# A change to a kernel

A Trainium2 kernel in raw Bass. Each change is traced through the code before it is run; then its result is given, and at the end why.

## The inputs

From the reference program:

~~~python
D_MODEL = 1024
BATCH = 1
SEQ = 512
DEPTH = 1
CHUNK = 64
GMLP_BLOCK = 128
GMLP_WIDTH = D_MODEL
GMLP_GROUPS = 8
GMLP_GROUP_DIM = GMLP_WIDTH // GMLP_GROUPS
MLSTM_HEADS = 4
MLSTM_HEAD_DIM = 256
MLSTM_WIDTH = MLSTM_HEADS * MLSTM_HEAD_DIM
CONV_K = 4
FFN_DIM = 4 * D_MODEL
EPS = 1e-6
OFF_U = 0
OFF_V = OFF_U + GMLP_WIDTH
OFF_Q = OFF_V + GMLP_WIDTH
OFF_K = OFF_Q + MLSTM_WIDTH
OFF_MV = OFF_K + MLSTM_WIDTH
OFF_O = OFF_MV + MLSTM_WIDTH
OFF_I = OFF_O + MLSTM_WIDTH
OFF_F = OFF_I + MLSTM_HEADS
OFF_GA = OFF_F + MLSTM_HEADS
OFF_GB = OFF_GA + D_MODEL
IN_COLS = OFF_GB + D_MODEL
_first_inputs = first_inputs
_narrow_inputs = first_inputs
DEPTH_2 = 2
HEAD_DIM = 64
A_HEADS = 4
DILATED_PATTERNS = ((128, 1), (512, 4), (2048, 16))
WIN_BLOCK = 64
B_HEADS = 8
MLA_Q_LORA = 384
MLA_KV_LORA = 256
MLA_NOPE = 64
MLA_ROPE = 32
MLA_V = 64
ROPE_THETA = 10000.0
C_HEADS = 4
DIFF_QK = 32
DIFF_V = 64
D_FF = 2816
QUERY_BLOCK = 128
NEG_INF = -1e30
def setup_inputs(seed=0):
    out = dict(first_inputs(seed))
    for name, value in second_inputs(seed + 1).items():
        if name != "x":
            out[name + "_2"] = value
    return out
def setup_inputs(seed=0):
    import zlib
    import numpy as np
    out = dict(_drawn_inputs(seed))
    spreads = {}
    factors = {'conv_b': 6.487,
     'ffn1_norm_2': 8.0,
     'mix_norm_2': 8.0,
     'mla_q_norm_2': 8.0,
     'mla_w_uq_2': 5.788,
     'mla_kv_norm_2': 8.0,
     'diff_lambda_q1_2': 8.0,
     'diff_lambda_k1_2': 8.0,
     'diff_lambda_q2_2': 8.0,
     'diff_lambda_k2_2': 8.0,
     'diff_head_norm_2': 41.789,
     'ffn2_norm_2': 8.0,
     'final_norm_2': 8.061}
    for name, (base, spread) in spreads.items():
        noise = np.random.default_rng([zlib.crc32(name.encode()), seed]).standard_normal(out[name].shape)
        drawn = base * np.exp(spread * noise) if base else spread * noise
        out[name] = __import__('jax').numpy.asarray(drawn.astype(out[name].dtype))
    for name, factor in factors.items():
        out[name] = (out[name] * factor).astype(out[name].dtype)
    return out
~~~

## The kernel

This version passes the check below. Parts that the changes do not touch are left out, as marked.

~~~python
import math
from contextlib import ExitStack
import numpy as np
import concourse.bass as bass
from concourse import mybir
F32 = mybir.dt.float32
I32 = mybir.dt.int32
ACT = mybir.ActivationFunctionType
ALU = mybir.AluOpType
AX_X = mybir.AxisListType.X
P = 128
S = 512
ST = S // P
D = 1024
DT = D // P
EPS = 1e-6
TWO_PI = 2.0 * math.pi
HEADS = 4
HEAD_DIM = 256
VT = HEAD_DIM // P
GROUPS = 8
CONV_K = 4
FF_TILES = 4 * D // P
LAYERS = 2
F_TILES = 2816 // P
A_HEADS, B_HEADS, C_HEADS = 4, 8, 4
NOPE, ROPE = 64, 32
Q_TILES, KV_TILES = 3, 2
SCALE_A = 64.0**-0.5
SCALE_B = (NOPE + ROPE) ** -0.5
# ... lines 31 to 39 left out
def each(name, n, first=0):
# ... lines 41 to 58 left out
HALF = S // 2
F_HALF = F_TILES // 2
F_ORDER = [f for q in range(F_HALF) for f in (q, q + F_HALF)]
UP_QUADS, DOWN_QUADS = [[0, 1, 2, 3]], [[0, 1, 2, 3], [4, 5, 6, 7], [8, 9, 10]]
FF_HALF = FF_TILES // 2
FF_QUADS = [list(range(4 * n, 4 * n + 4)) for n in range(FF_HALF // 4)]
DOWN_PAIRS = DT // 2
# ... lines 66 to 71 stand in the diff
    phases += [("ff1", 0, FF_HALF, UP_QUADS), ("ff2", 0, DOWN_PAIRS, FF_QUADS)]
    for layer in range(LAYERS):
        phases += [("up_a", layer, F_TILES, UP_QUADS), ("down_a", layer, DOWN_PAIRS, DOWN_QUADS),
                   ("in", layer, IN_PAIRS, UP_QUADS), ("out2", layer, DOWN_PAIRS, UP_QUADS),
                   ("up_b", layer, F_TILES, UP_QUADS), ("down_b", layer, DOWN_PAIRS, DOWN_QUADS)]
    for name, layer, n, groups in phases:
# ... lines 78 to 81 left out
SEVENS, SEVEN_CHUNKS = seven_order()
SEVEN_AT = {x: n for n, x in enumerate(SEVENS)}
SEVEN_CHUNK_AT = {x[:3]: n for n, x in enumerate(SEVEN_CHUNKS)}
def half_turns():
    halves = []
    for n, (name, _, pair) in enumerate(SEVENS):
        last = halves[-1] if n else 0
# ... lines 89 to 91 left out
def half_of(number):
    return HALVES[number]
# ... lines 94 to 99 left out
SQUARE_COUNTS = [(("n2", 0), DT), (("a", 0), 2 * DT)]
for _y in range(LAYERS):
    SQUARE_COUNTS += [(("m", _y), DT), (("q", _y), 3), (("kv", _y), 2), (("b", _y), DT), (("a", _y + 1), DT)]
SQUARES = {x: sum(n for _, n in SQUARE_COUNTS[:at]) for at, (x, _) in enumerate(SQUARE_COUNTS)}
def starts(first, second):
    at, found = 0, {}
# ... lines 106 to 112 left out
    found, counts, at = {}, {}, 0
    for name, n in TILES_1 + TILES_2:
        for _ in range(n):
# ... lines 116 to 125 left out
COL1 = starts(COLS_1, [])
# ... lines 127 to 130 left out
N_COLS = N_COLS_1 + LAYERS * N_COLS_2
# ... lines 132 to 138 left out
OUT_ROWS = [0, 1, 3, 4, 2, 6, 7, 5]
# ... lines 140 to 156 left out
    for layer in range(LAYERS):
# ... lines 158 to 170 left out
TURN = turn_uses()
TURN_BANKS = (4, 5, 7)
TURN_READS = {at: (engine, n) for at, engine, n in TURN.values()}
Q_IN, KV_IN, PE_IN, QC_IN, KC_IN, QA_IN, KA_IN = 0, 3, 5, 6, 8, 10, 12
def build(nc: bass.Bass, A: dict, out: bass.AP):
    with ExitStack() as ctx:
        names = {}
        def sb(name, shape, dtype=F32):
            return ctx.enter_context(nc.sbuf_tensor(name, shape, dtype))
        def sem(name):
            if name not in names:
                names[name] = ctx.enter_context(nc.semaphore(name))
            return names[name]
        h = sb("h", [P, DT, S])
        xn = sb("xn", [P, DT, S])
        ring = sb("ring", [P, RING, SLOT_UNITS * UNIT])
        cols = sb("cols", [P, N_COLS])
# ... lines 188 to 192 left out
        ps = ctx.enter_context(nc.psum_tensor("ps", [P, 8, S], F32))
        ident, swap, ones = consts[:, IDENT, :], consts[:, SWAP, :], consts[:, ONES, :]
        def part(at, tiles, width=S):
# ... lines 196 to 227 left out
        ssq = sb("ssq", [P, S])
        nrm = sb("nrm", [P, 3, ST])
# ... lines 230 to 235 left out
        square_of = part(27392, 2)
        gate_w = arena[:, 26624:27392].rearrange("p (b s) -> p b s", b=3)
        gate_out = arena[:, 14336:15104].rearrange("p (b s) -> p b s", b=3)
        up_w = sb("up_w", [P, 1, S])
# ... lines 240 to 279 left out
        def gate_of(number):
            if SEVENS[number][0] == "out2":
                return gate_out
            return gate1 if number < FIRST_PAIRS else gate_w
# ... lines 284 to 304 left out
        def evacuated_count(name, t, layer=0):
# ... lines 306 to 309 left out
        def bank_ap(name, t, layer=0):
# ... lines 311 to 346 left out
        def pe_product(pe, name, moving, layer=0, ready=None, between=None, late=None):
            K, upc, total, per = SHAPES[name]
            per_chunks = per * K // upc
            def body(it, places):
# ... lines 351 to 354 left out
                for group in order:
                    for u, k in group:
# ... lines 357 to 361 left out
                        if ready is not None and u == 0:
                            pe.wait_ge(*ready(k))
                        slot = chunk(name, unit // upc, it, per_chunks, layer)[0]
                        w = ring[:, slot, (unit % upc) * UNIT:(unit % upc + 1) * UNIT]
                        mm = nc.tensor.matmul(bank_ap(name, u), w, moving(k), start=(k == 0), stop=(k == K - 1))
                        if (unit + 1) % upc == 0:
                            mm.then_inc(sem(f"used{slot}"), 1)
                        elif k == K - 1:
                            mm.then_inc(sem(f"{name}_tile"), 1)
# ... lines 371 to 373 left out
        def pe_token_product(pe, name, half, tile_base, layer=0, between=None):
            for c in range(2):
                wait_chunk(pe, name, 2 * half + c, layer=layer)
            for st in range(ST):
                wait_bank(pe, name, tile_base + st, layer=layer)
                for k in range(DT):
                    slot = chunk(name, 2 * half + k // 4, 0, 0, layer)[0]
                    w = ring[:, slot, (k % 4) * S:(k % 4 + 1) * S]
                    mm = nc.tensor.matmul(bank_ap(name, tile_base + st, layer), xn[:, k, st * P:(st + 1) * P], w,
                                          start=(k == 0), stop=(k == DT - 1))
                    if st == ST - 1 and k % 4 == 3:
                        mm.then_inc(sem(f"used{slot}"), 1)
                    elif k == DT - 1:
                        mm.then_inc(sem(f"{name}_tile"), 1)
                if between is not None:
                    between(st)
        def wait_token_tile(eng, name, half, st, layer=0, halves=2):
            if st == ST - 1:
                slot, before = chunk(name, 2 * half + 1, 0, 0, layer)
                eng.wait_ge(sem(f"used{slot}"), before + 1)
            else:
                eng.wait_ge(sem(f"{name}_tile"), 3 * half + st + 1 + layer * 3 * halves)
        N_LAST = 1
# ... lines 397 to 402 stand in the diff
        def dve_add_square(dve, q, slot_buf, into=None):
            total = ssq[:, :] if into is None else into
            dve.wait_ge(sem("sq_made"), q + 1)
            nc.vector.tensor_tensor(total, total, slot_buf, ALU.add).then_inc(sem("sq_added"), 1)
            dve.drain()
        def pe_busy(bank, n):
            for _ in range(n):
                nc.tensor.matmul(ps[:, bank, :], ones, consts[:, 0:4, :], start=True, stop=True)
        def pe_norm(pe, n, last_square):
            pe_busy(5, 3)
            pe_norm_sums(pe, last_square)
            pe_busy(5, 2)
            pe_norm_scale(pe, n)
        def pe_norm_sums(pe, last_square):
            pe.wait_ge(sem("sq_added"), last_square)
            for st in range(ST):
                mm = nc.tensor.matmul(ps[:, 7, st:st + 1], ssq[:, st * P:(st + 1) * P], ones[:, 0:1],
                                      start=True, stop=True)
            mm.then_inc(sem("nrm_sum"), 1)
        def pe_norm_scale(pe, n):
            pe.wait_ge(sem("nrm_diag"), n + 1)
            nc.tensor.matmul(ps[:, 6, :], ones, ssq[:, :], start=True, stop=True).then_inc(sem("nrm_scale"), 1)
        def dve_norm(dve, n, width):
            dve.wait_ge(sem("nrm_sum"), n + 1)
            nc.vector.tensor_scalar(nrm[:, 0, :], ps[:, 7, 0:ST], 1.0 / width, EPS, ALU.mult, ALU.add)
            dve.drain()
            nc.vector.reciprocal(nrm[:, 1, :], nrm[:, 0, :]).then_inc(sem("nrm_recip"), 1)
            dve.wait_ge(sem("nrm_root"), n + 1)
            for st in range(ST):
                last = nc.vector.tensor_scalar(ssq[:, st * P:(st + 1) * P], ident, nrm[:, 2, st:st + 1], None,
                                               ALU.mult)
            last.then_inc(sem("nrm_diag"), 1)
            dve.wait_ge(sem("nrm_scale"), n + 1)
            nc.vector.memset(ssq[:, :], 0.0)
            dve.drain()
        def act_norm(act, n):
            act.wait_ge(sem("nrm_recip"), n + 1)
            nc.scalar.activation(nrm[:, 2, :], nrm[:, 1, :], ACT.Sqrt).then_inc(sem("nrm_root"), 1)
        def scaled(dve, dst, src, gain, name):
            nc.vector.scalar_tensor_tensor(dst, src, gain, ps[:, 6, :], ALU.mult, ALU.mult)\
                .then_inc(sem(name), 1)
        block = ctx.enter_context(nc.Block())
        @block.sync
        def _(sp):
            def load_one(name, src, units, total, layer):
                for c in range(total):
                    slot, before = chunk(name, c, 0, 0, layer)
                    wait(sp, f"used{slot}", before)
                    nc.sync.dma_start(ring[:, slot, 0:units * UNIT], src[layer * total + c, :, :])\
                        .then_inc(sem(f"landed{slot}"), 16)
            def load_down(name, src, layer):
                for c in range(3 * DOWN_PAIRS):
                    slot, before = chunk(name, c, 0, 0, layer)
                    cols_c = 4 * len(DOWN_QUADS[c % 3]) * UNIT
                    wait(sp, f"used{slot}", before)
# ... lines 458 to 461 left out
            for name, c in ORDER_1:
                slot, before = chunk(name, c, 0, 0, 0)
                wait(sp, f"used{slot}", before)
                src = A["w_ada"][DT * int(name[3]) + c, :, :] if name.startswith("ada") else A["w_" + name][c, :, :]
                nc.sync.dma_start(ring[:, slot, :], src).then_inc(sem(f"landed{slot}"), 16)
            for layer in range(LAYERS):
                load_one("up_a", A["w_up_a"], 16, 22, layer)
                load_down("down_a", A["w_down_a"], layer)
                load_one("in", A["w_in2"], 16, 7, layer)
                load_one("in_v", A["w_in_v"], 16, 2, layer)
                load_one("uq", A["w_uq"], 9, 2, layer)
                load_one("ukv", A["w_ukv"], 16, 1, layer)
# ... lines 474 to 482 stand in the diff
            nc.gpsimd.dma_start(c_row, A["c_row"]).then_inc(sem("in_c"), 16)
            nc.gpsimd.dma_start(cols[:, :], A["cols"]).then_inc(sem("in_cols"), 16)
            nc.gpsimd.dma_start(wif[:, :, :], A["w_if"]).then_inc(sem("in_gates"), 16)
            nc.gpsimd.dma_start(gate_b[:, :], A["gate_b"]).then_inc(sem("in_gates"), 16)
# ... lines 487 to 526 left out
            pool.wait_ge(sem("xg"), DT)
            nc.gpsimd.dma_start(pos_i, A["pos"]).then_inc(sem("in_pos"), 16)
            for layer in range(LAYERS):
                pool.wait_ge(sem("xg"), DT * (3 * layer + 2))
                for tiles in (q_b, k_b):
                    nc.gpsimd.memset(tiles[96:128, 0:B_HEADS:2, :], 0.0).then_inc(sem("zeros"), 1)
                    nc.gpsimd.memset(tiles[0:32, 1:B_HEADS:2, :], 0.0).then_inc(sem("zeros"), 1)
# ... lines 534 to 554 left out
        @block.tensor
        def _(pe):
            pe.wait_ge(sem("in_consts"), 16)
            for t in range(DT):
                if t == 0:
                    pe_busy(4, 5)
# ... lines 561 to 570 stand in the diff
                read = ahead(bank0) if ahead is not None else {}
                for n, quads in enumerate(groups):
# ... lines 573 to 578 stand in the diff
                    if by_quads:
                        places = [(product, i) for i in range(len(quads)) for product in order]
                    for product, i in places:
                        at, half = homes[product]
                        out_ap = ps[:, bank0 + at, half * HALF:(half + 1) * HALF]
                        place = {"a": 0, "e": 1, "g": 3}.get(product)
                        if place is not None:
                            w = ring[:, slot, place * width + i * UNIT:place * width + (i + 1) * UNIT]
                        else:
                            j = {"d": 0, "b": 1, "c": 2, "f": 3}[product]
                            w = sums_of(chunk_number + n)[:, j * width + i * UNIT:j * width + (i + 1) * UNIT]
                            if waits or number < FIRST_PAIRS and i == 0:
                                pe.wait_ge(*summed(chunk_number + n, product))
                            waits = False
                        if ready is not None:
                            pe.wait_ge(*ready(product, quads[i]))
                        if at in read:
                            pe.wait_ge(*read.pop(at))
                        mm = nc.tensor.matmul(out_ap, w, operand(product, quads[i]), start=at not in opened,
                                              stop=last_chunk and i == len(quads) - 1, skip_group_check=True)
# ... lines 599 to 604 stand in the diff
                return {"a": xn[:, q, 0:HALF], "e": xn[:, q + 4, 0:HALF], "f": xn[:, q + 4, HALF:S],
                        "d": x1_t[:, 0, q, :], "c": x1_t[:, 1, q, :], "b": x1_t[:, 2, q, :],
                        "g": x1_t[:, 3, q, :]}[product]
            pe_busy(4, 4)
            pe.wait_ge(sem("in_gates"), 32)
# ... lines 610 to 614 left out
            for k in range(DT):
# ... lines 616 to 618 left out
                mm = nc.tensor.matmul(ps[0:36, 5, :], wif[:, k, :], xn[:, k, :], start=(k == 0), stop=(k == DT - 1))
            mm.then_inc(sem("gates_made"), 1)
# ... lines 621 to 628 left out
            pe.wait_ge(sem("pair_taken"), SEVEN_AT["u", 0, 2] + 1)
            for g in range(GROUPS):
                wait_bank(pe, "mix", g)
                pe.wait_ge(sem("v_normed"), ST)
                for nb in range(ST):
                    mm = nc.tensor.matmul(bank_ap("mix", g)[:, nb * P:(nb + 1) * P], v_tok[:, nb, g * P:(g + 1) * P],
                                          ws_t[:, g, :], start=True, stop=True)
                mm.then_inc(sem("mix_tile"), 1)
# ... lines 637 to 647 left out
            pe.wait_ge(sem("pair_taken"), FIRST_PAIRS - 1)
            def spread_rows(st):
                if st == 1:
                    pe.wait_ge(sem("rows_ready"), 1)
                    pe.wait_ge(sem("pair_taken"), FIRST_PAIRS)
# ... lines 653 to 655 left out
                    mm.then_inc(sem("a_cols"), 1)
# ... lines 657 to 707 left out
            def row_sums(*names):
                def put(bank0, read):
                    for name, layer, at, source in names:
                        e = ROW_AT[name, layer]
                        pe.wait_ge(sem("sq_added"), SQUARES[name if name != "s1" else "a", layer] + at)
                        nc.tensor.matmul(row_bank_ap(name, layer), ones, source, start=True, stop=True)\
                            .then_inc(sem("row_sum"), 1)
                        read[row_bank(name, layer) - bank0] = (sem("row_read"), e + 1)
# ... lines 716 to 719 left out
            def ff1_ready(product, quad):
                if product in "aef":
                    return sem("xn2"), 2 * quad + (1 if product == "a" else 2)
                return sem("xn2_sums"), quad + 1
            def first_up_ready(product, quad):
                if product in "aef":
                    return sem("xg"), 2 * quad + (1 if product == "a" else 2)
                return sem("xg0_sums"), {"d": 1, "c": 2, "b": 3, "g": 4}[product]
            def operand_ready(idx):
                def ready(product, quad):
                    if product in "aef":
                        return sem("xg"), DT * idx + 2 * quad + (1 if product == "a" else 2)
# ... lines 732 to 746 left out
            def out2_operand(product, q):
                low, high = mixed[OUT_ROWS[q]], mixed[OUT_ROWS[q + 4]]
                return {"a": low[:, 0:HALF], "e": high[:, 0:HALF], "f": high[:, HALF:S], "d": low[:, HALF:S],
                        "c": out_t(0, q), "b": out_t(1, q), "g": out_t(2, q)}[product]
            def down_operand(product, q):
                return {"a": hid2[:, q, 0:HALF], "e": hid2[:, q + F_HALF, 0:HALF], "f": hid2[:, q + F_HALF, HALF:S],
                        "d": hid2[:, q, HALF:S], "c": hid_t[:, 0, q, :], "b": hid_t[:, 1, q, :],
                        "g": hid_t[:, 2, q, :]}[product]
            for p in range(FF_HALF):
                seven("ff1", 0, p, UP_QUADS, ff1_operand, ff1_ready if p == 0 else None,
                      "aefcdbg" if p == 0 else "aebdgcf", by_quads=p == 0)
# ... lines 758 to 763 stand in the diff
                    if p == 0 and idx == 0:
                        seven(name, layer, p, UP_QUADS, up_operand, first_up_ready, "aefdcbg")
                    elif p == 0:
                        seven(name, layer, p, UP_QUADS, up_operand, operand_ready(idx), "aefdcbg", by_quads=True)
                    elif p == 1 and idx == 0:
                        seven(name, layer, p, UP_QUADS, up_operand, None, "ebdgcaf",
                              ahead=row_sums(("s1", 0, 2 * DT, ssq[:, :]), ("a", 0, 2 * DT, rs[:, :])))
                    elif p == 1:
                        seven(name, layer, p, UP_QUADS, up_operand, None, "ebdgcaf",
                              ahead=row_sums((tag, layer, DT, ssq[:, :])))
                    else:
# ... lines 775 to 780 stand in the diff
            for layer in range(LAYERS):
                ffn("a", 3 * layer, layer)
                def turn_keys(bank0):
                    pe.wait_ge(sem("projected"), 14 * layer + PE_IN + 1)
                    nc.tensor.matmul(ps[:, bank0 + 3, :], swap, proj[:, PE_IN, :], start=True, stop=True)\
# ... lines 786 to 794 left out
                for p in range(IN_PAIRS):
                    if p == 0:
                        seven("in", layer, p, UP_QUADS, up_operand, operand_ready(3 * layer + 1), "aefdcbg", by_quads=True)
                    elif p in (1, 3, 4, 5):
                        ahead = {1: row_sums(("m", layer, DT, ssq[:, :])), 3: row_sums(("q", layer, 3, ssq[:, :])),
# ... lines 800 to 803 left out
                pe.wait_ge(sem("pair_taken"), SEVEN_AT["in", layer, IN_PAIRS - 1])
                pe_token_product(pe, "in_v", 0, 0, layer)
                pe.wait_ge(sem("pair_taken"), SEVEN_AT["in", layer, IN_PAIRS - 1] + 1)
# ... lines 807 to 812 left out
                for t in range(4):
                    wait_bank(pe, "uk", t, layer=layer)
                    for k in range(KV_TILES):
                        w = ring[:, slot, (t * KV_TILES + k) * UNIT:(t * KV_TILES + k + 1) * UNIT]
                        mm = nc.tensor.matmul(bank_ap("uk", t), w, proj[:, KV_IN + k, :], start=(k == 0),
                                              stop=(k == KV_TILES - 1))
                    mm.then_inc(sem("uk_tile"), 1)
                for t in range(ST):
                    wait_bank(pe, "uv", t, layer=layer)
                    for k in range(KV_TILES):
                        w = ring[:, slot, (8 + 4 * k) * UNIT:(12 + 4 * k) * UNIT]
                        mm = nc.tensor.matmul(bank_ap("uv", t), proj[:, KV_IN + k, t * P:(t + 1) * P], w,
                                              start=(k == 0), stop=(k == KV_TILES - 1))
                    mm.then_inc(sem("uv_tile" if t < ST - 1 else f"used{slot}"), 1)
                def scores(n):
# ... lines 828 to 851 left out
                    mm.then_inc(sem("scores"), 1)
                def turn(n):
                    kind, _, i = step(n)
                    for u in ((i % 2,) if kind == "C" else (0, 1)):
# ... lines 856 to 861 left out
                        for kt in range(ST):
                            mm = nc.tensor.transpose(turn_bank((layer, "turn", n, u))[:, kt * P:(kt + 1) * P],
                                                     prob(unit)[:, kt * P:(kt + 1) * P], ident)
                        mm.then_inc(sem("turned"), 1)
                def weigh(j):
# ... lines 867 to 870 left out
                    for kt in range(ST):
                        for u in range(2):
# ... lines 873 to 878 left out
                            mm = nc.tensor.matmul(ps[64 * u:64 * u + 64, 6, :], v, probs_t[2 * (j % 2) + u][:, kt, :],
                                                  start=(kt == 0), stop=(kt == ST - 1))
                    mm.then_inc(sem("weighed"), 1)
                    pe.wait_ge(sem("inverted"), 8 * layer + j + 1)
                    wait_turn_bank(pe, (layer, "norm", j))
                    for i in range(ST):
                        for u in range(2):
                            mm = nc.tensor.matmul(turn_bank((layer, "norm", j))[64 * u:64 * u + 64, i * P:(i + 1) * P],
                                                  inv_p[:, j % 2, u, i:i + 1].to_broadcast([P, 64]), ident,
                                                  start=True, stop=True)
                    mm.then_inc(sem("turned"), 1)
# ... lines 890 to 894 left out
                for n in range(ATT_STEPS + 7):
# ... lines 896 to 899 left out
                    if pair_ending(n - 4) is not None:
                        weigh(pair_ending(n - 4))
                    if head_pair(n - 7) is not None:
                        head_sums(head_pair(n - 7))
                for p in range(DOWN_PAIRS):
                    seven("out2", layer, p, UP_QUADS, out2_operand,
# ... lines 906 to 913 stand in the diff
                act.wait_ge(sem("pair_a"), number + 1)
                wait(act, "pair_taken", number)
                nc.scalar.activation(gate_of(number)[:, 2, :], ps[:, 4 * half_of(number) + 3, 0:HALF], ACT.Copy)\
                    .then_inc(sem("first_taken"), 1)
            def first_pairs(name, places, function, used=None):
                n = dict(FIRST_PRODUCTS)[name]
                for p in range(n):
                    number = SEVEN_AT[name, 0, p]
                    take_first(number)
                    act.wait_ge(sem("pair_taken"), number + 1)
                    if used is not None:
                        wait(act, used, 2 * p - 2)
                    made = (gate1[:, 0:2, :].rearrange("p o s -> p (o s)"), up_w[:, 0, :])
                    for i in range(2):
                        nc.scalar.activation(places(2 * p + i), made[i], function).then_inc(sem("first_read"), 1)
# ... lines 929 to 937 left out
            nc.scalar.activation(rs[:, :], rs[:, :], ACT.Exp, scale=-0.5).then_inc(sem("first_root"), 1)
            for k in range(DT):
                act.wait_ge(sem("gain_col"), k + 1)
                act.wait_ge(sem("normed"), k + 1)
                nc.scalar.activation(xn[:, k, :], xn[:, k, :], ACT.Identity, bias=mod[:, k:k + 1],
                                     scale=gain1[:, k:k + 1]).then_inc(sem("xn1"), 1)
# ... lines 944 to 947 left out
            act.wait_ge(sem("lam_dots"), 2 * LAYERS)
            nc.scalar.activation(lam_s[:, :], lam_s[:, :], ACT.Exp).then_inc(sem("lam_exp"), 1)
            act.wait_ge(sem("m_rows"), 1)
            nc.scalar.activation(rows[:, 5, :], rows[:, 5, :], ACT.Exp, scale=-1.0).then_inc(sem("rows_ready"), 1)
            for half in range(2):
                for st in range(ST):
                    t = ST * half + st
                    wait_token_tile(act, "v", half, st)
# ... lines 956 to 958 left out
            nc.scalar.activation(nrm[:, 2, :], nrm[:, 1, :], ACT.Sqrt).then_inc(sem("v_root"), 1)
# ... lines 960 to 973 left out
            for half in range(2):
                for st in range(ST):
# ... lines 976 to 983 left out
                    for n in SPREADS[st] if half == 0 else ():
# ... lines 985 to 989 left out
                        last.then_inc(sem("spread_read"), 1)
# ... lines 991 to 996 left out
            for hd in range(HEADS):
                for v in range(VT):
                    act.wait_ge(sem("cell_values"), VT * hd + v + 1)
                    nc.scalar.activation(tmp[:, (VT * hd + v) % 4, :], ps[:, 4 + v, :], ACT.Square).then_inc(sem("cell_sq"), 1)
                act.wait_ge(sem("cell_sums"), hd + 1)
                nc.scalar.activation(neg_m[:, hd, :], ps[:, 6, :], ACT.Square, scale=EPS**0.5).then_inc(sem("cell_floor"), 1)
# ... lines 1003 to 1014 left out
            def gained(tiles, gain):
                for u in tiles:
                    nc.scalar.activation(xn[:, u, :], h[:, u, :], ACT.Copy, scale=gain(u)).then_inc(sem("xg"), 1)
            for p in range(DOWN_PAIRS):
# ... lines 1019 to 1021 left out
                if p == 3:
                    act.wait_ge(sem("sq_added"), SQUARES["a", 0] + 12)
                act.wait_ge(sem("h_made"), 2 * p + 2)
                gained((p, p + 4), lambda u: gain_a[:, u:u + 1])
                for i, u in enumerate((p, p + 4)):
                    at = SQUARES["a", 0] + 4 * p + 2 * i
                    first, second = (xn[:, 3, :], xn[:, 7, :]) if p < 3 else (square_of[:, 0, :], square_of[:, 1, :])
# ... lines 1029 to 1033 left out
            def ffn(tag, layer, gain):
                at = 2 * layer + (tag == "b")
                for p in range(F_TILES):
                    take_first(SEVEN_AT["up_" + tag, layer, p])
                    if p == 0:
                        root(tag, layer, rs[:, :])
                        if at == 0:
                            nc.scalar.activation(rq, rq, ACT.Sqrt).then_inc(sem("row_root"), 1)
                    act.wait_ge(sem("gate_scaled"), at * F_TILES + p + 1)
                    nc.scalar.activation(gate_w[:, 0:2, :], gate_w[:, 0:2, :], ACT.Silu).then_inc(sem("gated"), 1)
                    if at == 0 and p in (14, 18):
                        n = p // 4 - 3
                        act.wait_ge(sem("angles"), n + 1)
                        tab = (cos_t, sin_t)[n]
# ... lines 1048 to 1057 stand in the diff
                at = N_COLS_1 + layer * N_COLS_2 + COL2[name]
                return lambda u: cols[:, at + u:at + u + 1]
            for layer in range(LAYERS):
                ffn("a", layer, gain_of("mix", layer))
                def square_in(name, t):
                    act.wait_ge(sem("projected"), 14 * layer + t + 1)
                    q = SQUARES[name, layer] + t - (KV_IN if name == "kv" else Q_IN)
# ... lines 1065 to 1085 left out
                for t in range(6):
                    wait_tile(act, "uq", t, 0, layer)
                    if t > 1:
                        hd = 2 * t - 4
                        nc.scalar.activation(q_b[0:64, hd, :], bank_ap("uq", t)[0:64], ACT.Copy, scale=SCALE_B)
                        last = nc.scalar.activation(q_b[64:128, hd + 1, :], bank_ap("uq", t)[64:128], ACT.Copy,
                                                    scale=SCALE_B)
                    else:
                        last = nc.scalar.activation(qr[:, t, :], bank_ap("uq", t), ACT.Copy, scale=SCALE_B)
                    last.then_inc(evacuated("uq", t), 1)
# ... lines 1096 to 1100 left out
                for t in range(ST):
# ... lines 1102 to 1106 left out
                    nc.scalar.activation(v_b[:, t, :], bank_ap("uv", t), ACT.Copy).then_inc(evacuated("uv", t), 1)
# ... lines 1108 to 1137 left out
                def head_root(c):
                    wait_turned(act, (layer, "head", c))
                    nc.scalar.activation(head_tmp[:, 1, :], turn_bank((layer, "head", c)), ACT.Ln, bias=eps_col,
                                         scale=1.0 / 64).then_inc(sem("turns_act"), 1)
# ... lines 1142 to 1144 left out
                for n in range(ATT_STEPS + 8):
# ... lines 1146 to 1151 left out
                    if head_pair(n - 6) is not None:
                        head_square(head_pair(n - 6))
                    if head_pair(n - 7) is not None:
                        head_root(head_pair(n - 7))
                for p in range(DOWN_PAIRS):
                    take_first(SEVEN_AT["out2", layer, p])
                    act.wait_ge(sem("h_mixed"), 8 * layer + 2 * p + 2)
# ... lines 1159 to 1166 stand in the diff
            def ada_chunk(g, k):
                slot, before = chunk(f"ada{g}", k, 0, 0, 0)
                dve.wait_ge(sem(f"landed{slot}"), 16 * before + 16)
                for n, t in enumerate(ADA_TILES[DT * g + k]):
                    w = ring[:, slot, n * D:(n + 1) * D]
                    b_ada = COL1["b_ada"] + t
                    last = nc.vector.tensor_tensor_reduce(w, w, c_row, 1.0, cols[:, b_ada:b_ada + 1], ALU.mult, ALU.add,
                                                          mod[:, t:t + 1])
                last.then_inc(sem(f"used{slot}"), 1)
                dve.drain()
            def next_sums(chunk_number):
                name, layer, c, quads = SEVEN_CHUNKS[chunk_number]
# ... lines 1179 to 1191 left out
            def wait_used(chunk_number):
                name, layer, c, _ = SEVEN_CHUNKS[chunk_number]
                slot, before = chunk(name, c, 0, 0, layer)
                dve.wait_ge(sem(f"used{slot}"), before + 1)
            def two(ap):
                return ap.rearrange("p (o s) -> p o s", o=1).to_broadcast([P, 2, HALF])
            def take_pair_of_tiles(number):
                bank0 = 4 * half_of(number)
                halves = ps[:, bank0:bank0 + 4, :].rearrange("p b (o s) -> p (b o) s", o=2)
                name, layer, pair = SEVENS[number]
                groups = {"ff2": 4, "down_a": 3, "down_b": 3}.get(name, 1)
                wait_used(SEVEN_CHUNK_AT[name, layer, (pair + 1) * groups - 1])
                dve.wait_ge(sem("first_taken"), number + 1)
                gate = gate_of(number)
                nc.vector.tensor_tensor(gate[:, 0:3:2, :], two(gate[:, 2, :]), halves[:, 0:2, :], ALU.add)
                dve.drain()
                nc.vector.tensor_tensor(gate[:, 1:3, :], two(gate[:, 2, :]), halves[:, 3:5, :], ALU.add)
                dve.drain()
                nc.vector.tensor_tensor(up_w[:, 0, :].rearrange("p (o s) -> p o s", o=2), two(gate[:, 2, :]),
# ... lines 1211 to 1216 stand in the diff
                take_pair_of_tiles(SEVEN_AT[name, 0, p])
                dve.drain()
            nc.vector.memset(eps_col, EPS).then_inc(sem("eps_set"), 1)
            dve.wait_ge(sem("in_cols"), 16)
            dve.wait_ge(sem("c_act"), 1)
            norm1 = COL1["norm1"]
# ... lines 1223 to 1462 left out
            nc.vector.tensor_tensor(gain_a, final1, cols[:, N_COLS_1 + COL2["ffn_a"]:N_COLS_1 + COL2["ffn_a"] + DT],
                                    ALU.mult).then_inc(sem("gain_made"), 1)
# ... lines 1465 to 1473 left out
                        .then_inc(sem("h_made"), 1)
# ... lines 1475 to 1477 left out
                    dve.wait_ge(sem("xg"), DT)
# ... lines 1479 to 1521 left out
                dve.wait_ge(sem("xg"), DT * idx + 2 * q + 2)
# ... lines 1523 to 1578 left out
            def ffn(tag, layer, idx):
# ... lines 1580 to 1613 left out
                        tables(p)
                down0 = chunk0 + F_TILES
                follows = {"a": ("in", layer, 0), "b": ("up_a", layer + 1, 0)}[tag] in SEVEN_CHUNK_AT
                for p in range(DOWN_PAIRS):
                    last = p == DOWN_PAIRS - 1
# ... lines 1619 to 1624 stand in the diff
                    nc.vector.tensor_tensor(h[:, p + 4, :], h[:, p + 4, :], up_w[:, 0, :], ALU.add).then_inc(sem("h_made"), 1)
                    if follows:
                        quad_sums(idx, p)
                        if last:
                            next_sums(down0 + 3 * p + 4)
                    base = SQUARES[("m", layer) if tag == "a" else ("a", layer + 1)]
                    for i in range(2):
                        dve_add_square(dve, base + 2 * p + i, square_of[:, i, :])
            for layer in range(LAYERS):
# ... lines 1634 to 1644 left out
                for p in range(IN_PAIRS):
                    number = SEVEN_AT["in", layer, p]
# ... lines 1647 to 1770 left out
                for p in range(DOWN_PAIRS):
                    take_pair_of_tiles(SEVEN_AT["out2", layer, p])
                    dve.drain()
                    made = gate_out[:, 0:2, :].rearrange("p o s -> p (o s)")
                    nc.vector.tensor_tensor(h[:, p, :], h[:, p, :], made, ALU.add).then_inc(sem("h_mixed"), 1)
                    nc.vector.tensor_tensor(h[:, p + 4, :], h[:, p + 4, :], up_w[:, 0, :], ALU.add)\
                        .then_inc(sem("h_mixed"), 1)
                    if p < DOWN_PAIRS - 1:
                        next_sums(out0 + p + 2)
                    quad_sums(3 * layer + 2, p)
                    if p == DOWN_PAIRS - 1:
                        next_sums(out0 + p + 2)
# ... lines 1783 to 1791 stand in the diff
    K = w.shape[0] // P
    w = w[:, order].reshape(K, P, -1, P).transpose(2, 0, 1, 3).reshape(-1, upc, P, P)
    return np.ascontiguousarray(w.transpose(0, 2, 1, 3).reshape(-1, P, upc * P))
def quads(w, pairs, groups):
    K = w.shape[0] // P
    t = w.reshape(K, P, -1, P).transpose(0, 2, 1, 3)
    chunks = np.zeros((len(pairs) * len(groups), P, 16 * P), np.float32)
    for c, ((m0, m1), group) in enumerate((p, g) for p in pairs for g in groups):
        blocks = [t[q + half, m] for m in (m0, m1) for half in (0, K // 2) for q in group]
        chunks[c, :, :len(blocks) * P] = np.stack(blocks, axis=1).reshape(P, -1)
    return chunks
def wide(w):
    K = w.shape[0] // P
    return np.ascontiguousarray(w.reshape(K // 4, 4, P, S).transpose(0, 2, 1, 3).reshape(-1, P, 4 * S))
def lay_out(x):
# ... lines 1807 to 1830 left out
    for n, tag in ((1, "a"), (2, "b")):
        ups, downs = [], []
        for layer in range(LAYERS):
            gate = f[f"ffn{n}_w_gate_2"][layer].reshape(D, F_TILES, 1, P)
# ... lines 1835 to 1842 left out
    order = np.concatenate([b0 + np.arange(384), b0 + 384 + np.arange(256), kpe, c0 + np.arange(512),
                            a0 + np.arange(512)])
# ... lines 1845 to 1848 left out
    for layer in range(LAYERS):
# ... lines 1850 to 1856 left out
        w_ukv.append(np.concatenate([keys, vals], axis=2))
# ... lines 1858 to 1862 left out
    half = ROPE // 2
# ... lines 1864 to 1870 left out
    for scale, odd in ((SCALE_A, 0), (SCALE_C, 1)):
        parts += [np.repeat([[-scale / SLOPES[2 * (2 * t + u) + odd]] for u in range(2)], 64, axis=0) for t in range(2)]
    for layer in range(LAYERS):
# ... lines 1874 to 1895 left out
def kernel(**inputs):
    import concourse.bacc as bacc
    from concourse.bass_utils import run_bass_kernel_spmd
    arrays = lay_out(inputs)
    nc = bacc.Bacc("TRN2", target_bir_lowering=False, num_devices=1)
    aps = {name: nc.dram_tensor(f"in_{name}", a.shape, mybir.dt.from_np(a.dtype), kind="ExternalInput").ap()
           for name, a in arrays.items()}
# ... lines 1903 to 1907 stand in the diff
~~~

## The check

Each version is built for the chip and then run in the instruction-level simulator with its race detector on. The run must end, and the outputs must be finite and agree with the reference within bounds. A version can fail by a data race, a semaphore race, a deadlock, NaN or inf, wrong values, a read of memory that it has not written, or a refusal by the build. The simulator fills memory that was never written with NaN and refuses most reads of bytes that still belong to an earlier tile.

## Change 1, to the kernel above

~~~diff
--- before.py
+++ after.py
@@ -66,6 +66,9 @@
 IN_PAIRS = 7
 FIRST_PRODUCTS = [("u", 4), ("ga", 4), ("o", 4), ("gb", 4), ("qk", 8)]
 FIRST_PAIRS = sum(n for _, n in FIRST_PRODUCTS)
+END_TILES = ((0, 4, 1, 5), (2, 6, 7, 3))
+END_BANKS = [((0, 0), "act"), ((0, 1), "act"), ((0, 2), "dve"), ((1, 0), "act"), ((1, 1), "dve"), ((1, 2), "act"),
+             ((1, 3), "dve"), ((0, 3), "dve")]
 def seven_order():
     pairs, chunks = [], []
     phases = [(name, 0, n, UP_QUADS) for name, n in FIRST_PRODUCTS]
@@ -397,6 +400,11 @@
         def row_bank(name, layer):
             pair = ROW_PAIR[name]
             return 4 * half_of(SEVEN_AT[pair[0], layer, pair[1]]) + (2 if name == "s1" else 3)
+        def end_bank(half, st):
+            last = half_of(len(SEVENS) - 1)
+            return 4 * (last if half else 1 - last) + st
+        def end_row(half, st):
+            return h[:, ST * half + st, :]
         def act_square(act, q, slot_buf, src, scale=1.0):
             wait(act, "sq_added", q - 1)
             nc.scalar.activation(slot_buf, src, ACT.Square, scale=scale).then_inc(sem("sq_made"), 1)
@@ -474,9 +482,11 @@
                 load_one("out2", A["w_out2"], 16, 4, layer)
                 load_one("up_b", A["w_up_b"], 16, 22, layer)
                 load_down("down_b", A["w_down_b"], layer)
-            for t in range(DT):
-                sp.wait_ge(sem("result"), t + 1)
-                nc.sync.dma_start(out[:, t, :], h[:, t, :]).then_inc(sem("stored"), 16)
+            made = {"act": 0, "dve": 0}
+            for (half, st), engine in END_BANKS:
+                made[engine] += 1
+                sp.wait_ge(sem(f"result_{engine}"), made[engine])
+                nc.sync.dma_start(out[:, ST * half + st, :], end_row(half, st)).then_inc(sem("stored"), 16)
             sp.wait_ge(sem("stored"), 16 * DT)
         @block.gpsimd
         def _(pool):
@@ -561,10 +571,13 @@
                 pe.wait_ge(sem("first_sq"), t + 1)
                 mm = nc.tensor.matmul(ps[:, 6, :], ones, first_sq[:, t, :], start=(t == 0), stop=(t == DT - 1))
             mm.then_inc(sem("first_sum"), 1)
-            def seven(name, layer, pair, groups, operand, ready=None, order="aebdgcf", by_quads=False, ahead=None):
+            def seven(name, layer, pair, groups, operand, ready=None, order="aebdgcf", by_quads=False, ahead=None,
+                      last=None):
                 number, chunk_number = SEVEN_AT[name, layer, pair], SEVEN_CHUNK_AT[name, layer, pair * len(groups)]
                 bank0 = 4 * half_of(number)
                 homes = {"a": (3, 0), "e": (0, 0), "b": (0, 1), "g": (1, 0), "d": (1, 1), "c": (2, 0), "f": (2, 1)}
+                if last is not None:
+                    homes["f"] = (3, 1)
                 opened = set()
                 if half_last(number) is not None:
                     pe.wait_ge(sem("pair_taken"), half_last(number) + 1)
@@ -573,6 +586,8 @@
                     c = pair * len(groups) + n
                     slot = chunk(name, c, 0, 0, layer)[0]
                     width, last_chunk = len(quads) * UNIT, n == len(groups) - 1
+                    if last is not None and last_chunk:
+                        last()
                     wait_chunk(pe, name, c, layer=layer)
                     waits = True
                     places = [(product, i) for product in order for i in range(len(quads))]
@@ -599,6 +614,10 @@
                         opened.add(at)
                         if last_chunk and product == "a" and i == len(quads) - 1:
                             mm.then_inc(sem("pair_a"), 1)
+                            if last is not None:
+                                pe.wait_ge(sem("first_taken"), number + 1)
+                        elif last is not None and last_chunk and product in "bdg" and i == len(quads) - 1:
+                            mm.then_inc(sem("last_blocks"), 1)
                         elif (product, i) == places[-1]:
                             mm.then_inc(sem(f"used{slot}"), 1)
             def x1_operand(product, q):
@@ -758,6 +777,43 @@
             for p in range(DOWN_PAIRS):
                 seven("ff2", 0, p, FF_QUADS, ff2_operand,
                       (lambda product, quad: (sem("hid1_sums"), quad + 1)) if p == 0 else None)
+            end_squares = SQUARES["a", LAYERS]
+            def end_turn(place, blocks, done=True):
+                half, st = place
+                at = end_bank(half, st)
+                for block in blocks:
+                    u = END_TILES[half][block]
+                    mm = nc.tensor.transpose(ps[:, at, block * P:(block + 1) * P], xn[:, u, st * P:(st + 1) * P], ident)
+                if done:
+                    mm.then_inc(sem("end_turned"), 1)
+            def end_sums(squares, first=False, last=False):
+                for st in range(ST):
+                    mm = nc.tensor.matmul(ps[:, end_bank(0, 3), st:st + 1], squares[:, st * P:(st + 1) * P], ones[:, 0:1],
+                                          start=first and st == 0, stop=last, skip_group_check=True)
+                return mm
+            def end_first():
+                pe.wait_ge(sem("pair_taken"), len(SEVENS) - 1)
+                pe.wait_ge(sem("xg"), DT * 3 * LAYERS + 4)
+                for place, _ in END_BANKS[:3]:
+                    end_turn(place, range(4))
+                pe.wait_ge(sem("sq_added"), end_squares + 6)
+                end_sums(ssq, first=True)
+            def end_last():
+                pe.wait_ge(sem("last_read"), 1)
+                pe.wait_ge(sem("xg"), DT * 3 * LAYERS + 6)
+                for place, _ in END_BANKS[3:6]:
+                    end_turn(place, (0, 1), False)
+                pe.wait_ge(sem("sq_made"), end_squares + 7)
+                end_sums(square_of[:, 0, :])
+                pe.wait_ge(sem("sq_made"), end_squares + 8)
+                end_sums(square_of[:, 1, :], last=True).then_inc(sem("nrm_sum"), 1)
+                pe.wait_ge(sem("last_gained"), 2)
+                for place, _ in END_BANKS[3:6]:
+                    end_turn(place, (2, 3))
+                pe.wait_ge(sem("pair_taken"), len(SEVENS))
+                end_turn((1, 3), range(4))
+                pe.wait_ge(sem("nrm_recip"), N_LAST + 1)
+                end_turn((0, 3), range(4))
             def ffn(tag, idx, layer):
                 for p in range(F_TILES):
                     name = "up_" + tag
@@ -775,6 +831,9 @@
                         seven(name, layer, p, UP_QUADS, up_operand)
                 done = F_HALF * (2 * layer + (tag == "b"))
                 for p in range(DOWN_PAIRS):
+                    if (tag, layer, p) == ("b", LAYERS - 1, DOWN_PAIRS - 1):
+                        seven("down_b", layer, p, DOWN_QUADS, down_operand, None, "aebcgdf", last=end_first)
+                        continue
                     seven("down_" + tag, layer, p, DOWN_QUADS, down_operand,
                           (lambda product, quad: (sem("hid_sums"), done + quad + 1)) if p == 0 else None,
                           "aefcdbg" if p == 0 else "aebdgcf")
@@ -906,8 +965,7 @@
                           (lambda product, quad: (sem("out_sums"), 4 * layer + quad + 1)) if p == 0 else None,
                           "aefdcbg" if p == 0 else "aebdgcf", by_quads=p == 0)
                 ffn("b", 3 * layer + 2, layer)
-            pe.wait_ge(sem("pair_taken"), len(SEVENS))
-            pe_norm(pe, N_LAST, SQUARES["a", LAYERS] + DT)
+            end_last()
         @block.scalar
         def _(act):
             def take_first(number):
@@ -1048,10 +1106,14 @@
                         nc.scalar.activation(tab, tab, ACT.Sin).then_inc(sem("sines"), 1)
                 for p in range(DOWN_PAIRS):
                     take_first(SEVEN_AT["down_" + tag, layer, p])
+                    base = SQUARES[("m", layer) if tag == "a" else ("a", layer + 1)]
+                    if (tag, layer, p) == ("b", LAYERS - 1, DOWN_PAIRS - 1):
+                        for i, u in enumerate((p + 4, p)):
+                            act.wait_ge(sem("h_made"), DT * (at + 1) + 2 * p + i + 1)
+                            act_square(act, base + 2 * p + i, square_of[:, i, :], h[:, u, :])
+                        continue
                     act.wait_ge(sem("h_made"), DT * (at + 1) + 2 * p + 2)
-                    if gain is not None:
-                        gained((p, p + 4), gain)
-                    base = SQUARES[("m", layer) if tag == "a" else ("a", layer + 1)]
+                    gained((p, p + 4), gain)
                     for i, u in enumerate((p, p + 4)):
                         act_square(act, base + 2 * p + i, square_of[:, i, :], h[:, u, :])
             def gain_of(name, layer):
@@ -1159,8 +1221,15 @@
                     gained((p, p + 4), gain_of("ffn_b", layer))
                     for i, u in enumerate((p, p + 4)):
                         act_square(act, SQUARES["b", layer] + 2 * p + i, square_of[:, i, :], h[:, u, :])
-                ffn("b", layer, gain_of("ffn_a", layer + 1) if layer + 1 < LAYERS else None)
+                ffn("b", layer, gain_of("ffn_a", layer + 1) if layer + 1 < LAYERS
+                    else lambda u: cols[:, COL1["final2"] + u:COL1["final2"] + u + 1])
             act_norm(act, N_LAST)
+            act.drain()
+            for n, (place, engine) in enumerate(END_BANKS):
+                if engine == "act":
+                    act.wait_ge(sem("end_turned"), n + 1)
+                    nc.scalar.activation(end_row(*place), ps[:, end_bank(*place), :], ACT.Copy,
+                                         scale=nrm[:, 2, place[1]:place[1] + 1]).then_inc(sem("result_act"), 1)
         @block.vector
         def _(dve):
             nc.vector.memset(ssq[:, :], 0.0)
@@ -1211,6 +1280,33 @@
                                         halves[:, 2:4, :], ALU.add)
                 nc.vector.tensor_tensor(gate[:, 1, :], gate[:, 1, :], halves[:, 5, :], ALU.add)\
                     .then_inc(sem("pair_taken"), 1)
+            def take_last_pair(number):
+                bank0 = 4 * half_of(number)
+                halves = ps[:, bank0:bank0 + 4, :].rearrange("p b (o s) -> p (b o) s", o=2)
+                name, layer, pair = SEVENS[number]
+                low, high = h[:, pair, :], h[:, pair + 4, :]
+                gate = gate_of(number)
+                dve.wait_ge(sem("first_taken"), number + 1)
+                dve.wait_ge(sem("last_blocks"), 1)
+                nc.vector.tensor_tensor(gate[:, 0:3:2, :], two(gate[:, 2, :]), halves[:, 0:2, :], ALU.add)
+                dve.drain()
+                nc.vector.tensor_tensor(low[:, 0:HALF], low[:, 0:HALF], gate[:, 0, :], ALU.add)
+                dve.wait_ge(sem("last_blocks"), 3)
+                nc.vector.tensor_tensor(gate[:, 1:3, :], two(gate[:, 2, :]), halves[:, 3:5, :], ALU.add)
+                dve.drain()
+                nc.vector.tensor_tensor(up_w[:, 0, :].rearrange("p (o s) -> p o s", o=2), two(gate[:, 2, :]),
+                                        halves[:, 2:4, :], ALU.add).then_inc(sem("last_read"), 1)
+                dve.drain()
+                nc.vector.tensor_tensor(high, high, up_w[:, 0, :], ALU.add).then_inc(sem("h_made"), 1)
+                wait_used(SEVEN_CHUNK_AT[name, layer, pair * len(DOWN_QUADS) + len(DOWN_QUADS) - 1])
+                nc.vector.tensor_tensor(gate[:, 1, :], gate[:, 1, :], halves[:, 7, :], ALU.add)\
+                    .then_inc(sem("pair_taken"), 1)
+                dve.drain()
+                nc.vector.tensor_tensor(low[:, HALF:S], low[:, HALF:S], gate[:, 1, :], ALU.add).then_inc(sem("h_made"), 1)
+                dve.drain()
+                for u in (pair + 4, pair):
+                    gain = cols[:, COL1["final2"] + u:COL1["final2"] + u + 1]
+                    nc.vector.tensor_scalar(xn[:, u, :], h[:, u, :], gain, None, ALU.mult).then_inc(sem("last_gained"), 1)
             first_tile1 = gate1[:, 0:2, :].rearrange("p o s -> p (o s)")
             def take_first_pair(name, p):
                 wait(dve, "first_read", 2 * min(SEVEN_AT[name, 0, p], 16))
@@ -1619,6 +1715,9 @@
                     for j in range(2 if last else 3):
                         if j < 1 or follows or not last:
                             next_sums(down0 + 3 * p + j + 2)
+                    if last and not follows:
+                        take_last_pair(SEVEN_AT["down_" + tag, layer, p])
+                        break
                     take_pair_of_tiles(SEVEN_AT["down_" + tag, layer, p])
                     dve.drain()
                     nc.vector.tensor_tensor(h[:, p, :], h[:, p, :], first_tile(), ALU.add).then_inc(sem("h_made"), 1)
@@ -1783,9 +1882,16 @@
                     for i in range(2):
                         dve_add_square(dve, SQUARES["b", layer] + 2 * p + i, square_of[:, i, :])
                 ffn("b", layer, 3 * layer + 3)
-            dve_norm(dve, N_LAST, D)
-            for t in range(DT):
-                scaled(dve, h[:, t, :], h[:, t, :], cols[:, COL1["final2"] + t:COL1["final2"] + t + 1], "result")
+            dve.wait_ge(sem("nrm_sum"), N_LAST + 1)
+            nc.vector.tensor_scalar(nrm[:, 0, :], ps[:, end_bank(0, 3), 0:ST], 1.0 / D, EPS, ALU.mult, ALU.add)
+            dve.drain()
+            nc.vector.reciprocal(nrm[:, 1, :], nrm[:, 0, :]).then_inc(sem("nrm_recip"), 1)
+            dve.wait_ge(sem("nrm_root"), N_LAST + 1)
+            for n, (place, engine) in enumerate(END_BANKS):
+                if engine == "dve":
+                    dve.wait_ge(sem("end_turned"), n + 1)
+                    nc.vector.tensor_scalar(end_row(*place), ps[:, end_bank(*place), :], nrm[:, 2, place[1]:place[1] + 1], None,
+                                            ALU.mult).then_inc(sem("result_dve"), 1)
 def columns(v):
     return np.ascontiguousarray(v.reshape(-1, P).T)
 def units(w, order, upc):
@@ -1903,5 +2009,9 @@
     out = nc.dram_tensor("out_t", (P, DT, S), F32, kind="ExternalOutput").ap()
     build(nc, aps, out)
     r = run_bass_kernel_spmd(nc, [{f"in_{name}": a for name, a in arrays.items()}], core_ids=[0])
-    got = r.results[0]["out_t"]
-    return np.ascontiguousarray(got.transpose(1, 0, 2).reshape(D, S).T)[None]
+    got = r.results[0]["out_t"].reshape(P, 2, ST, DT // 2, P)
+    result = np.empty((ST, P, DT, P), np.float32)
+    for half, tiles in enumerate(END_TILES):
+        for block, t in enumerate(tiles):
+            result[:, :, t] = got[:, half, :, block].transpose(1, 0, 2)
+    return result.reshape(1, S, D)
~~~

### Trace

1. The diff, in its order.
 - New END_TILES, END_BANKS; `end_bank` and `end_row` map (half, st) to a PSUM bank and to `h[:, ST*half+st, :]`.
 - SP stores eight rows on `result_act` / `result_dve`.
 - `seven` gains `last`: f moves to home (3,1), with a callback before the last chunk, a wait on `first_taken`, and increments of `last_blocks`.
 - PE gains `end_turn`, `end_sums`, `end_first`, `end_last`; the last down_b pair uses order "aebcgdf"; the final `pe_norm` call goes.
 - ACT's last ffn now runs `gained` with final2 for p=0..2; the last pair squares h[7], then h[3]; ACT evacuates four banks.
 - DVE gains `take_last_pair`, and its last norm evacuates four banks.
 - The host reshapes `out_t`.

2. Does moving f upset the sums? Half-bank index is 2*bank+half: e=0, b=1, g=2, d=3, c=4, a=6, f=7. DVE computes gate0=a+e, gate2=a+b; gate1=gate2+d, gate2+=c; up_w=gate2+(g,d); then gate1+=halves[7]. The old code used halves[5] for f at (2,1). The algebra matches. In chunk 0, a opens bank 3 with start=True; f's start is False because 3 is in `opened`. The Trainium skill's PSUM page says a start clears the bits of the whole bank and a later non-start write overwrites where they are clear. f starts clean.

3. Can PE and another engine meet in a bank during the last chunk? ACT reads bank 3 after `pair_a`; PE waits `first_taken >= number+1` before e. f comes last, after that read. `last_blocks` increments on b, g, d (order a e b c g d f): value 1 means e and b are done, so DVE reads bank 0 while PE fills banks 2 and 1. Value 3 means c, g, d are done; DVE reads banks 1 and 2 while f fills bank 3. Matmuls complete in program order, by the skill's TensorE page. f's last matmul still reaches `places[-1]` and increments `used`, met by `wait_used` for chunk 3*3+2=11. No meeting.

4. Does `end_first` deadlock, sitting before chunk 11? It waits pair_taken len-1 (pair 2), xg 48+4 and sq_added base+6.
 - xg: DT initially, then five further blocks of 8 up to out2 of layer 1, is 48; p=0 and p=1 add tiles 0,4,1,5, giving 52. These are END_TILES[0].
 - sq_added base+6 comes from DVE's p=2 adds, before DVE starts p=3. They need ACT's p=2 squares, which precede `take_first` of p=3.
 None needs chunk 11. The printed waits form no cycle.

5. Are its banks free? The three transposed banks and the sum bank lie in half 1-last, and every earlier pair is taken. ACT's reads there are covered too, as `pair_taken` follows `first_taken`. xn[0,4,1,5] are written by ACT before xg 52. The overwrite of xn by `gained` follows h_made, which follows a `used` semaphore issued by PE after all up_b matmuls.

6. The sum bank: `end_sums(ssq, first=True)` starts only at st=0, clearing the bank; st=1..3 overwrite with clear bits. Could something clear them before the later additions? Chunk 11 writes the other half, and `end_last`'s transposes for (1,0), (1,1), (1,2) also lie there. The partial sums survive and squares 7 and 8 add to them. (0,3) is transposed only after `nrm_recip >= 2`, and DVE's read of columns 0:4 is drained before that reciprocal.

7. Last squares: ACT's q=base+6 waits sq_added base+5, and q=base+7 waits base+6; both are reached without the two skipped adds. Slot 0 last held q=base+4, whose add is done; slot 1 held base+5, likewise. PE waits sq_made base+7, then base+8. h_made order: DVE writes high (h[7]) first, then low (h[3]); ACT iterates (7, 3) with thresholds 32+6+1=39 and 40. These agree.

8. `take_last_pair` hazards. Low's first half reads gate0 after a drain, and nothing later writes gate0. The next two operations are separated by a drain. `gate[:,1]` is read after drains and drained again before low's second half. Both halves are drained before the final2 scaling into xn[7], xn[3]. ACT skips `gained` for this pair, so there is no second writer.

9. `end_last`: `last_read` is on the third PSUM read, after banks 0, 1 and 2 of the last half have all been read; halves[7] is in bank 3, untouched until pair_taken len(SEVENS). xg 54 covers tiles 2 and 6, blocks 0 and 1. `last_gained` 2 covers 7 and 3, blocks 2 and 3. `end_turned` totals 3, then 6, 7, 8, in END_BANKS order, so each n+1 wait names its own bank. Could PE overwrite a bank under an evacuating reader? Each bank is transposed in full before its increment and is not written again.

10. Does writing final rows into h race with readers? ACT writes h[0], h[1], h[4], h[6], whose DVE updates ACT had awaited through h_made. DVE writes h[2], h[3], h[5], h[7]; ACT's reads of them lie before sq_made base+8 or xg 54, both awaited by PE before `nrm_sum`, which DVE awaits. DVE's own reads of h[3] and h[7] are earlier on its queue, with a `dve.drain()` between them and these writes. `act.drain()` separates Sqrt from the use of nrm[:,2,st] as scale; DVE waits `nrm_root`.

11. Stores: act counts 1, 2 for (0,0), (0,1), 3 for (1,0), 4 for (1,2); dve counts 1 for (0,2), 2 for (1,1), 3 for (1,3), 4 for (0,3). Both match the engines' loop order, and each semaphore has one incrementer.

12. Values: a transpose gives token on the partition and feature on the free axis; ssq slices against ones give the sum of squares per token on its partition, so nrm[:,2,st] is the right scale. The host takes `got[:, half, :, block]`, (P, ST, P), turned to (ST, P, P), into result[:, :, t]. The reshape to (1, S, D) is right. The fp32 PSUM operands are legal for ACT and DVE, with one PSUM input each.

13. No SBUF is added; five net semaphore names are. The total depends on names in omitted lines and cannot be formed. `summed` is also omitted; its first summed product in this order is b, as in the usual "aebdgcf".

14. Weighing: no printed step yields a fault. The riskiest new access is PE's transposing into banks 0 to 2 of the last half while DVE still works on that pair; it is closed by `pe.wait_ge(sem("last_read"), 1)` together with f's move to bank 3. The forecast is a pass.

Verdict before the run: it passes the check (chance of passing: 88 in 100).

### Result

The version passed the check.

## Why change 1 passed

A near version failed with a data race:

~~~text
PsumBankConflict: PSUM bank conflict (core 0): DVE READ(ps) and the earlier PE WRITE(ps) both use PSUM bank 5, partitions 0-31, and nothing orders them: the earlier instruction is PE instruction #7343 and engine DVE is only synchronized with PE instructions through #7340.
Prior Instruction I-10301 :  PE Matmult out=[dt.float32@ps_set+2560:[[4096, 128], [1, 256]]] in=[dt.float32@arena_set+19456:[[33792, 128], [1, 256]], dt.float32@ring_set+7552:[[8192, 128], [1, 128]]] start_tensor_calc=False stop_tensor_calc=True tile_size=(128, 128) tile_position=(0, 0)  update:S[last_blocks]++1
[cut]
~~~

From that version to this one:

~~~diff
--- before.py
+++ after.py
@@ -833,5 +833,5 @@
                 for p in range(DOWN_PAIRS):
                     if (tag, layer, p) == ("b", LAYERS - 1, DOWN_PAIRS - 1):
-                        seven("down_b", layer, p, DOWN_QUADS, down_operand, None, "aebcdgf", last=end_first)
+                        seven("down_b", layer, p, DOWN_QUADS, down_operand, None, "aebcgdf", last=end_first)
                         continue
                     seven("down_" + tag, layer, p, DOWN_QUADS, down_operand,
@@ -1292,7 +1292,6 @@
                 dve.drain()
                 nc.vector.tensor_tensor(low[:, 0:HALF], low[:, 0:HALF], gate[:, 0, :], ALU.add)
-                dve.wait_ge(sem("last_blocks"), 2)
+                dve.wait_ge(sem("last_blocks"), 3)
                 nc.vector.tensor_tensor(gate[:, 1:3, :], two(gate[:, 2, :]), halves[:, 3:5, :], ALU.add)
-                dve.wait_ge(sem("last_blocks"), 3)
                 dve.drain()
                 nc.vector.tensor_tensor(up_w[:, 0, :].rearrange("p (o s) -> p o s", o=2), two(gate[:, 2, :]),
~~~

The place where the near version broke is DVE reading bank 1 of the last half while PE still fills it. `homes` puts g at (1,0) and d at (1,1), the same bank; `bank0` is 4, so it is bank 5. The read of `halves[:, 3:5, :]` takes d's half of bank 5 and c's half of bank 6. `dve.wait_ge(sem("last_blocks"), 3)` stands before it: the count reaches 3 only when b, g and d have all finished, and c precedes d. PE then has only f left, in bank 7.

The near version read after a count of 2 and waited for 3 afterwards. Its message names PE's write at ps+2560, bank 5's lower half, with `update:S[last_blocks]++1`: g's last matmul (7552 = 3·2048 + 3·384 + 256). DVE was synchronized through #7340, three matmuls before #7343, which is one product over quads 8, 9, 10. So d was likely the product counted second and g the third. The order string differs on the two sides of the diff, "aebcdgf" in the near version and "aebcgdf" here; with "aebcgdf" a count of 2 would already cover g.

The rule is from the message, and the Trainium skill's PSUM page agrees: guard by bank and quadrant, not address. Disjoint halves of one bank still conflict.

On a chip. No chip run of this version is shown, and a pass in the simulator leaves that open.

The trace in hindsight. The forecast was right. Step 3 decided it: it followed the order a e b c g d f and gave DVE banks 1 and 2 only at "Value 3 means c, g, d are done", with f in bank 3. That is the wait the near version placed too late. Step 14 picked `last_read` as riskiest; the near run shows `last_blocks` guards a closer conflict. Step 13 leaned on the omitted `summed` and on a semaphore total that could not be formed; the pass settles these for this build and the simulator.

To carry over. When an engine starts reading PSUM before the whole matmul group ends, check for each early read that the awaited count covers every product homed in the banks it touches, including those in the other half of the bank, or that PE waits for the read before it writes the rest, as it does here on `first_taken` before f.
